# A change to a kernel

A Trainium2 kernel in Tile for eight cores. Each change is traced through the code before it is run; then its result is given, and at the end why.

## The inputs

From the reference program:

~~~python
D_MODEL = 1024
BATCH = 1
SEQ = 512
DEPTH = 2
N_META = 16
CHUNK = 64
PAD = CHUNK - N_META
CONV_K = 4
RET_HEADS = 4
RET_DK = D_MODEL // 8
RET_DV = D_MODEL // 4
RET_QK = RET_HEADS * RET_DK
RET_VW = RET_HEADS * RET_DV
ROPE_BASE = 10000.0
GDN_HEADS = 4
GDN_DK = D_MODEL // 8
GDN_DV = D_MODEL // 4
GDN_QK = GDN_HEADS * GDN_DK
GDN_VW = GDN_HEADS * GDN_DV
AB_SIZES = (RET_QK, RET_QK, RET_VW, RET_VW, GDN_QK, GDN_QK, GDN_VW, GDN_HEADS, GDN_HEADS, GDN_VW)
AB_IN = 2 * RET_QK + 2 * RET_VW + 2 * GDN_QK + 2 * GDN_VW + 2 * GDN_HEADS
AB_OUT = RET_VW + GDN_VW
SSD_DINNER = 2 * D_MODEL
SSD_HEADDIM = 64
SSD_HEADS = SSD_DINNER // SSD_HEADDIM
SSD_GROUPS = 4
SSD_HPG = SSD_HEADS // SSD_GROUPS
SSD_DSTATE = 128
SSD_GN = SSD_GROUPS * SSD_DSTATE
SSD_CONV_CH = SSD_DINNER + 2 * SSD_GN
SSD_IN = SSD_DINNER + SSD_CONV_CH + SSD_HEADS
D_FF = 4 * D_MODEL
DN_ALPHA = (2 * DEPTH) ** 0.25
DN_BETA = (8 * DEPTH) ** -0.25
N_AB = (DEPTH + 1) // 2
N_C = DEPTH // 2
~~~

The reference program's inputs, by name, type and shape, before any split over the cores:

~~~text
x: bfloat16 [1, 512, 1024]
meta_tokens: bfloat16 [16, 1024]
ab_w_in: bfloat16 [1, 1024, 6152]
ab_ret_gn_w: bfloat16 [1, 1024]
ab_conv_q: bfloat16 [1, 4, 512]
ab_conv_k: bfloat16 [1, 4, 512]
ab_conv_v: bfloat16 [1, 4, 1024]
ab_A_log: bfloat16 [1, 4]
ab_dt_bias: bfloat16 [1, 4]
ab_gdn_norm_w: bfloat16 [1, 256]
ab_w_out: bfloat16 [1, 2048, 1024]
c_w_in: bfloat16 [1, 1024, 5152]
c_conv_w: bfloat16 [1, 4, 3072]
c_conv_b: bfloat16 [1, 3072]
c_A_log: bfloat16 [1, 32]
c_dt_bias: bfloat16 [1, 32]
c_D: bfloat16 [1, 32]
c_norm_w: bfloat16 [1, 2048]
c_w_out: bfloat16 [1, 2048, 1024]
mlp_w1: bfloat16 [2, 1024, 4096]
mlp_w2: bfloat16 [2, 4096, 1024]
ln1_w: bfloat16 [2, 1024]
ln1_b: bfloat16 [2, 1024]
ln2_w: bfloat16 [2, 1024]
ln2_b: bfloat16 [2, 1024]
~~~

## The kernel

This version passes the check below. Parts that the changes do not touch are left out, as marked.

~~~python
import numpy as np
import ml_dtypes
import concourse.bass as bass
from concourse import mybir
BF = mybir.dt.bfloat16
F32 = mybir.dt.float32
ACT = mybir.ActivationFunctionType
OP = mybir.AluOpType
GROUPS = [list(range(8))]
T = 528
P = 128
V = 33
HT = 264
ALPHA = 4.0 ** 0.25
# ... lines 15 to 18 left out
def _constants():
# ... lines 20 to 31 left out
    cb = np.concatenate([eye, upper] + [m.astype(np.float64) for m in masks] + [swap, cos, sin], 1)
    cf = np.concatenate([eye, upper], 1)
    ret = []
    for h in range(4):
# ... lines 36 to 40 left out
        ret.append(np.concatenate([dec * P ** -0.5, q * P ** -0.5, k, e], 1))
    return cb.astype(ml_dtypes.bfloat16), cf.astype(np.float32), np.stack(ret).astype(np.float32)
def kernel(tc, ins, outs):
# ... lines 44 to 51 left out
    with contextlib.ExitStack() as st:
        sb = st.enter_context(tc.sbuf_pool(name="main", bufs=1))
        psctx = contextlib.ExitStack()
        pp = psctx.enter_context(tc.psum_pool(name="psum", bufs=5))
        pf = psctx.enter_context(tc.psum_pool(name="psumf", bufs=3))
        share = {"oall": "wo0", "wo1": "wo0", "hT30": "hT10", "hT31": "hT11"}
        for q in range(2):
            for nm in ("part", "rec", "hid", "yR", "yA"):
                share[f"{nm}1{q}"] = f"{nm}0{q}"
            for a_ in ("l11", "l20", "l21"):
                for nm in ("zb", "sq", "hb", "rs"):
                    share[f"{a_}{q}{nm}"] = f"l10{q}{nm}"
            share[f"l11{q}z"] = f"l10{q}z"
            share[f"l21{q}z"] = f"l20{q}z"
        def S(shape, dt, name):
            return sb.tile(shape, dt, name=name, tag=share.get(name, name))
        def PS(shape, dt=F32):
# ... lines 69 to 75 stand in the diff
        def after(i, j):
            tc.add_manual_dep(i.ins, j.ins.name, mybir.DependencyInfo(mybir.DependencyClass.NoSync, mybir.DependencyReason.DATA),
                              reason="act table order")
        def behind_arms(i):
            tc.add_manual_dep(i.ins, cmp.cond_inst.name, mybir.DependencyInfo(mybir.DependencyClass.NoSync, mybir.DependencyReason.DATA),
                              reason="behind the arms")
        def table(name, fresh=False):
            i = nc.scalar.preload_act_table_set(name)
            if not fresh:
                for u in tab["users"]:
                    after(i, u)
            tab["load"], tab["users"] = i, []
        def act(*a, **kw):
            i = nc.scalar.activation(*a, **kw)
            if a[2] in (ACT.Exp, ACT.Ln, ACT.Silu):
                if tab["load"] is not None:
                    after(i, tab["load"])
                tab["users"].append(i)
            return i
        x = ins["x"]
        l0ctx = contextlib.ExitStack()
        l0 = l0ctx.enter_context(tc.sbuf_pool(name="l0", bufs=1))
        def S0(shape, dt, name):
            return l0.tile(shape, dt, name=name)
        fctx = contextlib.ExitStack()
        fp = fctx.enter_context(tc.sbuf_pool(name="front", bufs=1))
        xt = [fp.tile([P, 1024], BF, name=f"xt{i}") for i in range(4)]
        mt = fp.tile([16, 1024], BF, name="mt")
        cb = S([P, cb_np.shape[1]], BF, "cb")
        cf = S([P, cf_np.shape[1]], F32, "cf")
        ret = S([P, 258], F32, "ret")
        nc.sync.dma_start(out=mt[:], in_=ins["meta_tokens"][:, :])
        nc.sync.dma_start(out=cb[:, 0:128], in_=id_d[:, :])
# ... lines 109 to 135 left out
        def rload(which, keys, src, each):
            r0 = nrow[which]
# ... lines 138 to 155 left out
        for nm in ("ln1_w", "ln1_b", "ln2_w", "ln2_b"):
# ... lines 157 to 162 left out
        brow = S([1, 256], BF, "brow")
# ... lines 164 to 168 left out
        def big(name, kt, src, behind=None):
            t = S([P, kt, 1024], BF, name)
            for q in range(0, kt, 4):
                i = nc.sync.dma_start(out=t[:, q:q + 4, :], in_=src.rearrange("(k p) n -> p k n", p=P)[:, q:q + 4, :])
                if behind is not None:
                    tc.add_manual_dep(i.ins, behind.ins.name, mybir.DependencyInfo(mybir.DependencyClass.Sync, mybir.DependencyReason.DATA),
                                      reason="weights behind the exchange")
            return t
        wo = [None, None]
        w1 = [None, None]
        w2 = [None, None]
# ... lines 180 to 185 left out
        wo[0] = big("wo0", 16, ins["ab_w_out"][0])
        mlpw(0)
        wc = S([P, 8, 772], BF, "wc")
        Wc = ins["c_w_in"]
        ld(wc[:, :, 256:512], Wc[0, :, bass.ds(pid * 256 + 2048, 256)])
        ld(wc[:, :, 512:640], Wc[0, :, bass.ds(grp * 128 + 4096, 128)])
        ld(wc[:, :, 640:768], Wc[0, :, bass.ds(grp * 128 + 4608, 128)])
        ld(wc[:, :, 0:256], Wc[0, :, bass.ds(pid * 256, 256)])
        ld(wc[:, :, 768:772], Wc[0, :, bass.ds(pid * 4 + 5120, 4)])
        mlpw(1)
        identb = cb[:, 0:128]
        upb = cb[:, 128:256]
        mk = {b: cb[:, 256 + 128 * n:384 + 128 * n] for n, b in enumerate(LEVELS)}
        o_ = 256 + 128 * len(LEVELS)
        swapb = cb[:, o_:o_ + 128]
        cosb = cb[:, o_ + 128:o_ + 128 + T]
        sinb = cb[:, o_ + 128 + T:o_ + 128 + 2 * T]
        identf = cf[:, 0:128]
        upf = cf[:, 128:256]
        ones_ln = S([P, P], BF, "ones_ln")
        nc.vector.memset(ones_ln[:], 1.0 / 1024)
        ones_1 = S([P, P], BF, "ones_1")
        nc.vector.memset(ones_1[:], 1.0)
        ones_256 = S([P, P], BF, "ones_256")
        nc.vector.memset(ones_256[:], 1.0 / 256)
        ones_512 = S([P, P], BF, "ones_512")
        nc.vector.memset(ones_512[:], 1.0 / 512)
        eps5 = S([P, 1], F32, "eps5")
        nc.vector.memset(eps5[:], 1e-5)
        eps6 = S([P, 1], F32, "eps6")
        nc.vector.memset(eps6[:], 1e-6)
        one = S([P, 1], F32, "one")
        nc.vector.memset(one[:], 1.0)
        cA = S([P, 32], F32, "cA")
# ... lines 220 to 226 stand in the diff
        def col(key, j=0, n=1):
            which, r = rix[key]
            return (cA if which == "A" else cB)[:, r + j:r + j + n]
        def diag(key, name, eng, S=S):
            t = S([P, 4, P], BF, name)
            eng.tensor_tensor(t[:], identb.unsqueeze(1).to_broadcast([P, 4, P]), col(key, 0, 4).unsqueeze(2).to_broadcast([P, 4, P]), OP.mult)
            return t
        hT = S([P, 8, T], BF, "hT0")
        for i in range(-1, 4):
            n = 16 if i < 0 else 128
            src = mt if i < 0 else xt[i]
            t0 = 0 if i < 0 else 16 + 128 * i
            pt = PS([P, 8, n], BF)
            for k in range(8):
                nc.tensor.transpose(pt[:, k, :], src[0:n, 128 * k:128 * k + 128], cb[0:n, 0:n])
            nc.vector.tensor_copy(hT[:, 0:4, t0:t0 + n], pt[:, 0:4])
            (nc.scalar.copy if i in (0, 2) else nc.vector.tensor_copy)(hT[:, 4:8, t0:t0 + n], pt[:, 4:8])
        fctx.close()
        table(SET6, fresh=True)
        nega = S([P, 5], F32, "nega")
        scf = S([P, 14], F32, "scf")
        tab["load"], tab["users"] = None, []
        hown = [S([P, 8, V], F32, f"hown{a}") for a in range(2)]
        for a in range(2):
            nc.vector.tensor_copy(hown[a][:], hT[:, :, bass.ds(pid * V + HT * a, V)])
        def proj(wt, c0, evac):
            for j in range(2):
                p = PF([P, 264])
                for k in range(8):
                    mm(p[:], wt[:, k, c0:c0 + 128], hT[:, k, 264 * j:264 * j + 264], start=(k == 0), stop=(k == 7))
                evac(p, j)
        def softplus(sp, x, shape, pool, nm):
            def tl(s):
                return pool.tile(shape, F32, name=nm + s)
            ab, e, l, d = tl("ab"), tl("e"), tl("l"), tl("d")
            nc.vector.scalar_tensor_tensor(ab[:], x, -1.0, x, OP.mult, OP.max)
            act(e[:], ab[:], ACT.Exp, scale=-1.0)
            act(l[:], e[:], ACT.Ln, bias=one[0:shape[0]])
            nc.vector.tensor_scalar(d[:], e[:], 1.0, 1.0 - 1e-6, OP.add, OP.subtract)
            nc.vector.reciprocal(d[:], d[:])
            nc.vector.scalar_tensor_tensor(l[:], l[:], 1e-6, d[:], OP.add, OP.mult)
            nc.vector.tensor_tensor(l[:], l[:], e[:], OP.mult)
            nc.vector.scalar_tensor_tensor(sp, x, 0.0, l[:], OP.max, OP.add)
        def conv_silu(dg, src, dst, bias=None):
# ... lines 271 to 283 left out
        def proj_pre(n, engines=(0, 1)):
            def ev(p, j):
                dst = pre[n][:, 3 + 264 * j:267 + 264 * j]
# ... lines 287 to 295 left out
        yA = [S([P, 8, 2, V], BF, f"yA0{a}") for a in range(2)]
        with tc.If(pid >= 4) as cmp:
            with tc.sbuf_pool(name="ga", bufs=1) as gp:
# ... lines 299 to 301 left out
                X = G_([P, 5, P], BF, "X")
                Y = G_([P, 5, P], BF, "Y")
# ... lines 304 to 337 left out
                pg = PS([P, 5])
                mm(pg[:], upf, g[:], start=True, stop=True)
                gc = G_([P, 5], F32, "gc")
# ... lines 341 to 357 left out
                sq = {}
# ... lines 359 to 395 left out
                eR = G_([P, T], BF, "eR")
                act(eR[:, 0:512], pR[:].rearrange("p c t -> p (c t)"), ACT.Exp)
                act(eR[:, 512:T], p16[:, 0, :], ACT.Exp)
                egl = G_([P, 4], F32, "egl")
# ... lines 400 to 490 left out
                rs = G_([P, T], F32, "rs")
                gw = G_([P, 2, T], BF, "gw")
                pms = []
                for c, (t0, n) in enumerate(CH):
                    pv = PS([P, 256])
# ... lines 496 to 509 left out
                    po = PS([P, 2, n])
# ... lines 511 to 521 left out
                for gg in range(4):
# ... lines 523 to 529 left out
                    s0 = 4 * (gg % 2)
                    nc.vector.tensor_tensor(yA[gg // 2][:, s0:s0 + 4].rearrange("p s j f -> p j s f"), o[:, :, sl].rearrange("p j (s f) -> p j s f", s=4),
                                            rs[:, sl].rearrange("p (s f) -> p s f", s=4).unsqueeze(1).to_broadcast([P, 2, 4, V]), OP.mult)
        with cmp.Else():
            with tc.sbuf_pool(name="ra", bufs=1) as rp:
# ... lines 535 to 542 left out
                for n in range(2):
                    src = pre[n]
                    t1 = R_([P, T], BF, f"rt1{n}")
# ... lines 546 to 565 left out
                for c, (t0, n) in enumerate(CH):
# ... lines 567 to 576 left out
                    po = PS([P, 2, n])
                    for j in range(2):
                        mm(po[:, j, :], vt[0:n, c, 128 * j:128 * j + 128], att[0:n, c, 0:n], start=True, stop=(c == 0))
                        if c:
                            mm(po[:, j, :], Sb[:, 128 * j:128 * j + 128], qg[:, t0:t0 + n], start=False, stop=True)
                    nc.scalar.copy(o[:, :, t0:t0 + n], po[:])
                    if c < 4:
# ... lines 584 to 587 left out
                        else:
                            nc.vector.scalar_tensor_tensor(Sf[:], Sf[:], ret[:, 257:258], psu[:], OP.mult, OP.add)
                        nc.vector.tensor_copy(Sb[:], Sf[:])
                colT(cA, rowsA, 32)
                ob = R_([P, 2, T], BF, "ob")
                nc.vector.tensor_copy(ob[:], o[:])
                gw = R_([P, 2, T], BF, "gw")
                for j in range(2):
                    nc.vector.tensor_scalar(gw[:, j, :], gS[:, j, :], col("gn", j), None, OP.mult)
                table(SET6)
                for j in range(2):
                    sl = slice(264 * j, 264 * j + 264)
# ... lines 600 to 602 left out
                    nc.vector.tensor_tensor(o[:, :, sl], o[:, :, sl], pm[:].unsqueeze(1).to_broadcast([P, 2, 264]), OP.subtract)
                    act(ob[:, :, sl], o[:, :, sl], ACT.Square)
                    pv = PS([P, 264])
                    for a in range(2):
                        mm(pv[:], ones_256[:], ob[:, a, sl], start=(a == 0), stop=(a == 1))
                    rs = R_([P, 264], F32, f"rs{j}")
                    act(rs[:], pv[:], ACT.Ln, bias=eps5[:])
                    act(rs[:], rs[:], ACT.Exp, scale=-0.5)
                    nc.vector.tensor_tensor(o[:, :, sl], o[:, :, sl], rs[:].unsqueeze(1).to_broadcast([P, 2, 264]), OP.mult)
                    nc.vector.tensor_tensor(yA[j][:].rearrange("p s j f -> p j s f"), o[:, :, sl].rearrange("p j (s f) -> p j s f", s=8),
                                            gw[:, :, sl].rearrange("p j (s f) -> p j s f", s=8), OP.mult)
# ... lines 614 to 622 stand in the diff
            return late.tile(shape, dt, name=name, tag=share.get(name, name))
        def exchange(dst, src, stream, rearrange=None, repeat=None):
            with tc.collective(replica_groups=GROUPS, shared_outs=[dst], sems=1, stream=stream) as cc:
                (recv,) = cc.sems
                inc = cc.remote_dma_broadcast_einops(dst, src, remote_sem=recv, rearrange=rearrange, repeat=repeat)
# ... lines 628 to 732 stand in the diff
            after(nc.vector.tensor_copy(scf[:, 2:14], sc[:, 2:14]), op)
            act(nega[:, 1:5], scf[:, 2:6], ACT.Exp)
            nc.vector.tensor_scalar(nega[:, 1:5], nega[:, 1:5], -1.0, None, OP.mult)
            dmx = [diag(f"mx{j}", f"dmx{j}", nc.gpsimd) for j in range(2)]
            dmB = diag("mB", "dmB", nc.gpsimd)
            dmC = diag("mC", "dmC", nc.gpsimd)
            dI = S([P, 4, P], BF, "dI")
            for a in range(4):
                nc.gpsimd.tensor_scalar(dI[:, a, :], identb, scf[:, 10 + a:11 + a], None, OP.mult)
            nb = S([P, 2], F32, "nb")
            for q, key in enumerate(("mBb", "mCb")):
                nc.vector.tensor_scalar(nb[:, q:q + 1], col(key), -1.0, None, OP.mult)
            L1.update(nb=nb, dmx=dmx, dmB=dmB, dmC=dmC, dI=dI)
        def wo1_load(q0, q1, behind):
            if wo[1] is None:
                wo[1] = S([P, 16, 1024], BF, "wo1")
            for q in range(2 * q0, 2 * q1, 2):
                i = nc.sync.dma_start(out=wo[1][:, q:q + 2, :], in_=ins["c_w_out"][0].rearrange("(k p) n -> p k n", p=P)[:, q:q + 2, :])
                tc.add_manual_dep(i.ins, behind.ins.name, mybir.DependencyInfo(mybir.DependencyClass.Sync, mybir.DependencyReason.DATA),
                                  reason="weights behind the exchange")
        sb1 = st.enter_context(tc.sbuf_pool(name="m1", bufs=1))
        sbt = st.enter_context(tc.sbuf_pool(name="m1t", bufs=3))
# ... lines 755 to 761 stand in the diff
        for n in range(4):
            nc.gpsimd.memset(mpre[n][0][:, 0:3], 0.0)
        def sink0(a, z, hb):
# ... lines 765 to 781 stand in the diff
        yM = [SL([P, 8, 2, V], BF, f"yA1{a}") for a in range(2)]
# ... lines 783 to 837 stand in the diff
                    mm(pR[:, hh, :], sel[:, r:r + 1].to_broadcast([36, P]), gT[:], start=True, stop=True)
                E = sbt.tile([C, 4, C], F32, name="mE")
                nc.vector.tensor_tensor(E[:], pR[0:C], gc[:, 4 * c:4 * c + 4].unsqueeze(2).to_broadcast([C, 4, C]), OP.subtract)
                nc.vector.tensor_copy(egl[:, c, :], pR[:, :, C - 1])
                nc.vector.tensor_scalar(E[:], E[:], 0.0, None, OP.min)
# ... lines 843 to 899 stand in the diff
                if cg == 0:
                    nc.vector.tensor_copy(Sf[:], pS[:])
                else:
# ... lines 903 to 910 stand in the diff
                        hh = 2 * j + b
                        dst = py[64 * b:64 * b + 64, C * c:C * c + C]
                        mm(dst, xt[:, c, hh, :], dI[0:C, hh, 0:C], start=True, stop=False, skip_group_check=True)
                        mm(dst, xdt[:, c, hh, :], M[c][:, hh, :], start=False, stop=(cg == 0), skip_group_check=True)
# ... lines 915 to 922 stand in the diff
            rsm = S1([P, 4, V], F32, f"rsm{a}")
            pms = PL(a, [P, 4, V])
            act(ysq[:], yk, ACT.Square)
            for gg in range(4):
                for k in range(4):
                    mm(pms[:, gg, :], ones_512[:], ysq[:, 4 * gg + k, :], start=(k == 0), stop=(k == 3))
            act(rsm[:], pms[:], ACT.Ln, bias=eps6[:])
            act(rsm[:], rsm[:], ACT.Exp, scale=-0.5)
            nc.vector.tensor_tensor(yn[:], yk, col("c_norm", 0, 16).unsqueeze(2).to_broadcast([P, 16, V]), OP.mult)
# ... lines 932 to 938 stand in the diff
            oall = oalls[:, a]
# ... lines 940 to 946 stand in the diff
            if a == 0:
                nc.sync.dma_start(out=out[0, 0:17, :], in_=oall[16:V, 0, :])
# ... lines 949 to 952 stand in the diff
~~~

## The check

Each version is built for the chip and then run in the instruction-level simulator with its race detector on. The run must end, and the outputs must be finite and agree with the reference within bounds. A version can fail by a data race, a semaphore race, a deadlock, NaN or inf, wrong values, a read of memory that it has not written, or a refusal by the build. The simulator fills memory that was never written with NaN and refuses most reads of bytes that still belong to an earlier tile. Tile gives a tile its slot at its first write; tiles of one tag take their slots in the order in which the code first writes them, while other ready work may be reordered; a deadlock over slots is found when the kernel is built. The race detector takes semaphore waits and drains, with what follows from them, as order. Queue order serves between TensorE's matmuls and transposes, except in the row-tile case below; on another engine it does not order a compute instruction's write after an earlier compute instruction's read, whatever the distance. It also counts as data races, when nothing orders them, two engines on one PSUM bank and 32-partition quadrant, reads included; two matmuls from different row tiles of one tiling mode into one bank and quadrant; and two Pool instructions in which different Q7 cores both read or both write the same 16 partitions, the cores being counted from each operand's start partition. A wait on an engine's compute instruction covers its earlier compute instructions. Most reads of SBUF or PSUM bytes last written under another tensor's name are refused, padding included.

## Change 1, to the kernel above

~~~diff
--- before.py
+++ after.py
@@ -69,7 +69,17 @@
             return pp.tile(shape, dt, name="ps", tag="ps")
         def PF(shape, dt=F32):
             return pf.tile(shape, dt, name="pf", tag="pf")
-        mm = nc.tensor.matmul
+        pe = {"on": False, "last": None}
+        def chain(i):
+            if pe["on"]:
+                if pe["last"] is not None:
+                    after(i, pe["last"])
+                pe["last"] = i
+            return i
+        def mm(*a, **kw):
+            return chain(nc.tensor.matmul(*a, **kw))
+        def transpose(*a, **kw):
+            return chain(nc.tensor.transpose(*a, **kw))
         SET6 = "natural_log_exp_and_others"
         SILU = "silu_and_others"
         tab = {"load": None, "users": []}
@@ -220,7 +230,7 @@
         cB = S([P, P], F32, "cB")
         def colT(dst, rows, n, behind=None, PS=PS):
             p = PS([P, n], BF)
-            i = nc.tensor.transpose(p[:], rows[:], cb[0:n, 0:n])
+            i = transpose(p[:], rows[:], cb[0:n, 0:n])
             if behind is not None:
                 after(i, behind)
             nc.vector.tensor_copy(dst[:], p[:])
@@ -614,9 +624,10 @@
         tab["load"], tab["users"] = None, []
         l0ctx.close()
         psctx.close()
-        lanes = [st.enter_context(tc.psum_pool(name=f"lane{a}", bufs=4)) for a in range(2)]
-        def PL(a, shape, dt=F32):
-            return lanes[a].tile(shape, dt, name=f"pl{a}", tag=f"pl{a}")
+        lanes = [[st.enter_context(tc.psum_pool(name=f"lane{a}{q}", bufs=2)) for q in "sh"] for a in range(2)]
+        pe["on"] = True
+        def PL(a, shape, dt=F32, held=0):
+            return lanes[a][held].tile(shape, dt, name=f"pl{a}{held}", tag=f"pl{a}{held}")
         late = st.enter_context(tc.sbuf_pool(name="late", bufs=1))
         sbr = st.enter_context(tc.sbuf_pool(name="rot", bufs=3))
         def SL(shape, dt, name):
@@ -628,105 +639,114 @@
                 cc.wait_inc(recv, inc, acquire=[dst])
         def alltoall(dst, src, stream):
             exchange(dst, src, stream, rearrange="R p S f -> S p R f")
-        def outproj(a, wt, yr):
-            pz = PL(a, [P, 8, V])
-            for m in range(8):
-                for k in range(16):
-                    i = mm(pz[:, m, :], wt[:, k, 128 * m:128 * m + 128], yr[:, k, :], start=(k == 0), stop=(k == 15))
-            return pz, i
         def bc8(key):
             return col(key, 0, 8).unsqueeze(2).to_broadcast([P, 8, V])
-        def layernorm(lane, pz, hprev, wkey, bkey, name, want_f32=True, marks=None):
-            zb = SL([P, 8, V], BF, name + "zb")
-            sq = SL([P, 8, V], BF, name + "sq")
-            z = SL([P, 8, V], F32, name + "z")
-            rs = SL([P, V], F32, name + "rs")
-            hb = SL([P, 8, V], BF, name + "hb")
-            pst = PL(lane, [P, 2, V])
-            nc.vector.scalar_tensor_tensor(zb[:], hprev[:], ALPHA, pz[:], OP.mult, OP.add)
-            act(sq[:], zb[:], ACT.Square)
-            nc.vector.scalar_tensor_tensor(z[:], hprev[:], ALPHA, pz[:], OP.mult, OP.add)
-            for k in range(8):
-                i0 = mm(pst[:, 0, :], ones_ln[:], zb[:, k, :], start=(k == 0), stop=(k == 7))
-            for k in range(8):
-                i1 = mm(pst[:, 1, :], ones_ln[:], sq[:, k, :], start=(k == 0), stop=(k == 7))
-            if marks is not None:
-                marks += [i0, i1]
-            act(rs[:], pst[:, 0, :], ACT.Square)
-            v1 = nc.vector.tensor_tensor(rs[:], pst[:, 1, :], rs[:], OP.subtract)
-            v2 = nc.vector.tensor_scalar(rs[:], rs[:], 0.0, None, OP.max)
-            act(rs[:], rs[:], ACT.Ln, bias=eps5[:])
-            act(rs[:], rs[:], ACT.Exp, scale=-0.5)
-            after(nc.vector.tensor_tensor(z[:], z[:], pst[:, 0:1, :].to_broadcast([P, 8, V]), OP.subtract), v2)
-            nc.vector.tensor_tensor(z[:], z[:], bc8(wkey), OP.mult)
-            nc.vector.tensor_tensor(z[:], z[:], rs[:].unsqueeze(1).to_broadcast([P, 8, V]), OP.mult)
-            nc.vector.tensor_tensor(hb[:], z[:], bc8(bkey), OP.add)
-            if want_f32:
-                nc.gpsimd.tensor_tensor(z[:], z[:], bc8(bkey), OP.add)
-            return z, hb
+        class Norm:
+            def __init__(self, lane, pz, hprev, wkey, bkey, name, want_f32=True):
+                self.wkey, self.bkey, self.want = wkey, bkey, want_f32
+                self.zb = SL([P, 8, V], BF, name + "zb")
+                self.sq = SL([P, 8, V], BF, name + "sq")
+                self.z = SL([P, 8, V], F32, name + "z")
+                self.rs = SL([P, V], F32, name + "rs")
+                self.hb = SL([P, 8, V], BF, name + "hb")
+                self.lane = lane
+                nc.vector.scalar_tensor_tensor(self.zb[:], hprev[:], ALPHA, pz[:], OP.mult, OP.add)
+                act(self.sq[:], self.zb[:], ACT.Square)
+                nc.vector.scalar_tensor_tensor(self.z[:], hprev[:], ALPHA, pz[:], OP.mult, OP.add)
+            def st0(self):
+                self.pst = PL(self.lane, [P, 2, V])
+                for k in range(8):
+                    mm(self.pst[:, 0, :], ones_ln[:], self.zb[:, k, :], start=(k == 0), stop=(k == 7))
+            def st1(self):
+                z, rs, pst, hb = self.z, self.rs, self.pst, self.hb
+                for k in range(8):
+                    mm(pst[:, 1, :], ones_ln[:], self.sq[:, k, :], start=(k == 0), stop=(k == 7))
+                act(rs[:], pst[:, 0, :], ACT.Square)
+                nc.vector.tensor_tensor(rs[:], pst[:, 1, :], rs[:], OP.subtract)
+                v2 = nc.vector.tensor_scalar(rs[:], rs[:], 0.0, None, OP.max)
+                act(rs[:], rs[:], ACT.Ln, bias=eps5[:])
+                act(rs[:], rs[:], ACT.Exp, scale=-0.5)
+                after(nc.vector.tensor_tensor(z[:], z[:], pst[:, 0:1, :].to_broadcast([P, 8, V]), OP.subtract), v2)
+                nc.vector.tensor_tensor(z[:], z[:], bc8(self.wkey), OP.mult)
+                nc.vector.tensor_tensor(z[:], z[:], rs[:].unsqueeze(1).to_broadcast([P, 8, V]), OP.mult)
+                nc.vector.tensor_tensor(hb[:], z[:], bc8(self.bkey), OP.add)
+                if self.want:
+                    nc.gpsimd.tensor_tensor(z[:], z[:], bc8(self.bkey), OP.add)
+                return z, hb
+        class Out:
+            def __init__(self, l, a, wt, yr, hprev):
+                self.l, self.a, self.wt, self.yr, self.hprev = l, a, wt, yr, hprev
+                self.pz = PL(a, [P, 8, V], held=1)
+            def op(self, m0, m1):
+                for m in range(m0, m1):
+                    for k in range(16):
+                        i = mm(self.pz[:, m, :], self.wt[:, k, 128 * m:128 * m + 128], self.yr[:, k, :], start=(k == 0), stop=(k == 15))
+                if m1 == 8:
+                    self.last = i
+                    l, a = self.l, self.a
+                    if l == 0 and a == 0:
+                        layer1_constants(i)
+                    self.n = Norm(a, self.pz, self.hprev, f"ln1_w{l}", f"ln1_b{l}", f"l1{l}{a}")
+                    self.st0 = self.n.st0
+            def st1(self, t):
+                z, hb = self.n.st1()
+                gather(t, self.a, hb)
+                return z
+        class Mlp:
+            def __init__(self, l, hT, hprev, sink):
+                self.l, self.hT, self.hprev, self.sink = l, hT, hprev, sink
+                self.hid = [SL([P, 4, HT], BF, f"hid{l}{a}") for a in range(2)]
+                self.parts = [SL([P, 8, 8, V], BF, f"part{l}{a}") for a in range(2)]
+                self.recs = [SL([P, 8, HT], BF, f"rec{l}{a}") for a in range(2)]
+                self.n = [None, None]
+            def up(self, a, m0=0, m1=4):
+                l = self.l
+                for m in range(m0, m1):
+                    p = PL(a, [P, HT], held=m % 2)
+                    for k in range(8):
+                        mm(p[:], w1[l][:, k, 128 * m:128 * m + 128], self.hT[a][:, k, :], start=(k == 0), stop=(k == 7))
+                    r = sbr.tile([P, HT], F32, name="relu")
+                    act(r[:], p[:], ACT.Relu)
+                    e = nc.vector.tensor_tensor(self.hid[a][:, m, :], r[:], r[:], OP.mult)
+                    if m == 0 and l == 0 and a == 1:
+                        wo1_load(4, 6, e)
+            def down(self, a, m0=0, m1=8):
+                l = self.l
+                for m in range(m0, m1):
+                    p = PL(a, [P, HT], held=m % 2)
+                    for k in range(4):
+                        mm(p[:], w2[l][:, k, 128 * m:128 * m + 128], self.hid[a][:, k, :], start=(k == 0), stop=(k == 3))
+                    dst = self.parts[a][:, :, m, :]
+                    src = p[:].rearrange("p (s f) -> p s f", f=V)
+                    e = (nc.vector.tensor_copy if m % 2 and (a == 0 or m == 7) else nc.scalar.copy)(dst, src)
+                    if m == 0 and l == 0 and a == 0:
+                        wo1_load(0, 4, e)
+                if m1 == 8:
+                    alltoall(self.recs[a][:], self.parts[a][:].rearrange("p s m f -> p s (m f)"), a)
+            def ident(self, a):
+                l = self.l
+                q = PL(a, [P, 8, V], held=1)
+                for r in range(8):
+                    mm(q[:].rearrange("p m f -> p (m f)"), identb, self.recs[a][:, r, :], start=(r == 0), stop=(r == 7))
+                self.n[a] = Norm(a, q, self.hprev[a], f"ln2_w{l}", f"ln2_b{l}", f"l2{l}{a}", want_f32=(l == 0))
+            def st0(self, a):
+                self.n[a].st0()
+            def st1(self, a):
+                self.sink(a, *self.n[a].st1())
+            def first(self):
+                self.up(1)
+                self.ident(0)
+                self.down(1, 0, 2)
+                self.st0(0)
+                self.down(1, 2, 3)
+                self.st1(0)
+                self.down(1, 3, 8)
         def gather(t, a, hb):
             exchange(t[a][:].rearrange("p k (r f) -> p k r f", f=V), hb[:], a, repeat="R p k f -> S p k R f")
-        def mlp(l, hT, hprev, sink, between=None):
-            hid = [SL([P, 4, HT], BF, f"hid{l}{a}") for a in range(2)]
-            parts = [SL([P, 8, 8, V], BF, f"part{l}{a}") for a in range(2)]
-            recs = [SL([P, 8, HT], BF, f"rec{l}{a}") for a in range(2)]
-            def up(a):
-                for m in range(4):
-                    p = PL(a, [P, HT])
-                    for k in range(8):
-                        last = mm(p[:], w1[l][:, k, 128 * m:128 * m + 128], hT[a][:, k, :], start=(k == 0), stop=(k == 7))
-                    r = sbr.tile([P, HT], F32, name="relu")
-                    act(r[:], p[:], ACT.Relu)
-                    e = nc.vector.tensor_tensor(hid[a][:, m, :], r[:], r[:], OP.mult)
-                    if m == 0 and l == 0 and a == 1:
-                        wo1_load(4, 6, e)
-                return last
-            def down(a, behind={}):
-                for m in range(8):
-                    p = PL(a, [P, HT])
-                    for k in range(4):
-                        i = mm(p[:], w2[l][:, k, 128 * m:128 * m + 128], hid[a][:, k, :], start=(k == 0), stop=(k == 3))
-                        if k == 0 and m in behind:
-                            after(i, behind[m])
-                    dst = parts[a][:, :, m, :]
-                    src = p[:].rearrange("p (s f) -> p s f", f=V)
-                    if m % 2 and (a == 0 or m == 7):
-                        e = nc.vector.tensor_copy(dst, src)
-                    else:
-                        e = nc.scalar.copy(dst, src)
-                    if m == 0 and l == 0 and a == 0:
-                        wo1_load(0, 4, e)
-                alltoall(recs[a][:], parts[a][:].rearrange("p s m f -> p s (m f)"), a)
-            def finish(a, behind=None):
-                q = PL(a, [P, 8, V])
-                for r in range(8):
-                    i = mm(q[:].rearrange("p m f -> p (m f)"), identb, recs[a][:, r, :], start=(r == 0), stop=(r == 7))
-                    if behind is not None:
-                        after(i, behind)
-                marks = [i]
-                sink(a, *layernorm(a, q, hprev[a], f"ln2_w{l}", f"ln2_b{l}", f"l2{l}{a}", want_f32=(l == 0), marks=marks))
-                return marks
-            up(0)
-            down(0)
-            u = up(1)
-            marks = finish(0, u)
-            down(1, {0: marks[0], 2: marks[1], 3: marks[2]})
-            finish(1, between and between())
         def send(l, yA, a):
             yR = SL([P, 8, 2 * V], BF, f"yR{l}{a}")
             alltoall(yR[:], yA[a][:].rearrange("p s j f -> p s (j f)"), a)
             return yR[:].rearrange("p r (j f) -> p (r j) f", j=2)
-        def mix_out(l, wt, yk, hprev, prep):
-            t = [SL([P, 8, HT], BF, f"hT{2 * l + 1}{a}") for a in range(2)]
-            res = []
-            for a in range(2):
-                pz, op = outproj(a, wt, prep(a, yk[a]))
-                if l == 0 and a == 0:
-                    layer1_constants(op)
-                z, hb = layernorm(a, pz, hprev[a], f"ln1_w{l}", f"ln1_b{l}", f"l1{l}{a}")
-                gather(t, a, hb)
-                res.append(z)
-            return t, res
         L1 = {}
         def layer1_constants(op):
             colT(cB, rowsB, P, op, lambda sh, dt: PL(0, sh, dt))
@@ -755,7 +775,17 @@
         C = 88
         def S1(shape, dt, name):
             return sb1.tile(shape, dt, name=name, tag=name)
-        hT1, h1 = mix_out(0, wo[0], [send(0, yA, a) for a in range(2)], hown, lambda a, yk: yk)
+        hT1 = [SL([P, 8, HT], BF, f"hT1{a}") for a in range(2)]
+        yk = [send(0, yA, a) for a in range(2)]
+        o = [Out(0, a, wo[0], yk[a], hown[a]) for a in range(2)]
+        o[0].op(0, 8)
+        o[1].op(0, 1)
+        o[0].st0()
+        o[1].op(1, 3)
+        h1 = [o[0].st1(hT1), None]
+        o[1].op(3, 8)
+        o[1].st0()
+        h1[1] = o[1].st1(hT1)
         hT2 = [SL([P, 8, HT], BF, f"hT2{a}") for a in range(2)]
         h2 = [None, None]
         mpre = [[S1([P, HT + 3], BF, f"mpre{n}{a}") for a in range(2)] for n in range(4)]
@@ -765,17 +795,13 @@
             h2[a] = z
             gather(hT2, a, hb)
         def mproj(a, n, eng):
-            p = PL(a, [P, HT])
+            p = PL(a, [P, HT], held=n % 2)
             for k in range(8):
-                i = mm(p[:], wc[:, k, 256 + 128 * n:384 + 128 * n], hT2[a][:, k, :], start=(k == 0), stop=(k == 7))
+                mm(p[:], wc[:, k, 256 + 128 * n:384 + 128 * n], hT2[a][:, k, :], start=(k == 0), stop=(k == 7))
             e = (nc.vector.tensor_copy if eng == 0 else nc.scalar.copy)(mpre[n][a][:, 3:HT + 3], p[:])
             if a == 0:
                 nc.gpsimd.tensor_copy(mpre[n][1][:, 0:3], mpre[n][0][:, HT:HT + 3])
-            return i, e
-        def front():
-            mproj(0, 2, 0)
-            return mproj(0, 3, 1)[0]
-        mlp(0, hT1, h1, sink0, front)
+            return e
         dmx, dmB, dmC, dI, nb = (L1[q] for q in ("dmx", "dmB", "dmC", "dI", "nb"))
         Sb = [S1([P, 256], BF, f"mSb{c}") for c in range(5)]
         Sf = S1([P, 4, 64], F32, "mSf")
@@ -783,55 +809,62 @@
         def mixer(a):
             def t1(shape, dt, name):
                 return S1(shape, dt, f"{name}{a}")
-            def PM(shape, dt=F32):
-                return PL(a, shape, dt)
+            def PM(shape, dt=F32, held=0):
+                return PL(a, shape, dt, held)
             def sig(t):
                 act(t, t, ACT.Ln, bias=one[0:t.shape[0]])
                 act(t, t, ACT.Exp, scale=-1.0)
-            pdt = PM([C, 3, 4])
-            for c in range(3):
-                for k in range(8):
-                    mm(pdt[:, c, :], hT2[a][:, k, C * c:C * c + C], wc[:, k, 768:772], start=(k == 0), stop=(k == 7))
-            dtr = t1([C, 3, 4], F32, "dtr")
-            nc.vector.tensor_tensor(dtr[:], pdt[:], scf[0:C, 6:10].unsqueeze(1).to_broadcast([C, 3, 4]), OP.add)
             dt = t1([C, 3, 4], F32, "dt")
-            softplus(dt[:], dtr[:], [C, 3, 4], sb1, f"ms{a}")
             g = t1([C, 12], F32, "mg")
-            nc.vector.tensor_tensor(g[:].rearrange("p (c h) -> p c h", c=3), dt[:], nega[0:C, 1:5].unsqueeze(1).to_broadcast([C, 3, 4]), OP.mult)
-            if a:
-                mproj(a, 2, 0)
-                mproj(a, 3, 1)
-            pg = PM([C, 12])
-            mm(pg[:], upf[0:C, 0:C], g[:], start=True, stop=True)
             gc = t1([C, 12], F32, "mgc")
-            nc.vector.tensor_copy(gc[:], pg[:])
             g3 = t1([C, 3, 12], BF, "g3")
             gr = t1([C, 12], F32, "gr")
-            nc.vector.tensor_copy(g3[:, 0, :], gc[:])
-            nc.vector.tensor_tensor(gr[:], gc[:], g3[:, 0, :], OP.subtract)
-            nc.vector.tensor_copy(g3[:, 1, :], gr[:])
-            nc.vector.tensor_tensor(g3[:, 2, :], gr[:], g3[:, 1, :], OP.subtract)
-            pgT = PM([36, C], BF)
-            nc.tensor.transpose(pgT[:], g3[:].rearrange("p a b -> p (a b)"), identb[0:C, 0:C])
             gT = t1([36, C], BF, "gT")
-            nc.vector.tensor_copy(gT[:], pgT[:])
             Bf, Cf = t1([P, HT], BF, "Bf"), t1([P, HT], BF, "Cf")
-            tb = sbt.tile([P, 768], F32, name="mtmp")
-            pbc = []
-            for q, dg in enumerate((dmB, dmC)):
-                p = PM([P, HT])
-                for k in range(4):
-                    mm(p[:], dg[:, k, :], mpre[2 + q][a][:, k:k + HT], start=(k == 0), stop=(k == 3))
-                act(tb[:, HT * q:HT * q + HT], p[:], ACT.Exp, scale=-1.0, bias=nb[:, q:q + 1])
-                pbc.append(p)
-            sig(tb[:, 0:2 * HT])
-            for q, (dst, key) in enumerate(((Bf, "mBb"), (Cf, "mCb"))):
-                nc.vector.scalar_tensor_tensor(dst[:], pbc[q][:], col(key), tb[:, HT * q:HT * q + HT], OP.add, OP.mult)
             egl = t1([P, 3, 4], F32, "megl")
             w2d = t1([C, 3, 4], F32, "mw2d")
             eR = [t1([P, 4, C], BF, f"eR{c}") for c in range(3)]
             M = [t1([C, 4, C], BF, f"M{c}") for c in range(3)]
-            for c in range(3):
+            xt, xdt, xdd = (t1([C, 3, 4, 64], BF, nm) for nm in ("xt", "xdt", "xdd"))
+            Bt = t1([C, 3, P], BF, "Bt")
+            GT = t1([C, 3, C], BF, "GT")
+            zS = t1([P, 2, HT], BF, "zS")
+            H = {}
+            def d():
+                pdt = PM([C, 3, 4])
+                for c in range(3):
+                    for k in range(8):
+                        mm(pdt[:, c, :], hT2[a][:, k, C * c:C * c + C], wc[:, k, 768:772], start=(k == 0), stop=(k == 7))
+                dtr = t1([C, 3, 4], F32, "dtr")
+                nc.vector.tensor_tensor(dtr[:], pdt[:], scf[0:C, 6:10].unsqueeze(1).to_broadcast([C, 3, 4]), OP.add)
+                softplus(dt[:], dtr[:], [C, 3, 4], sb1, f"ms{a}")
+                nc.vector.tensor_tensor(g[:].rearrange("p (c h) -> p c h", c=3), dt[:], nega[0:C, 1:5].unsqueeze(1).to_broadcast([C, 3, 4]), OP.mult)
+            def gg():
+                pg = PM([C, 12])
+                mm(pg[:], upf[0:C, 0:C], g[:], start=True, stop=True)
+                nc.vector.tensor_copy(gc[:], pg[:])
+                nc.vector.tensor_copy(g3[:, 0, :], gc[:])
+                nc.vector.tensor_tensor(gr[:], gc[:], g3[:, 0, :], OP.subtract)
+                nc.vector.tensor_copy(g3[:, 1, :], gr[:])
+                nc.vector.tensor_tensor(g3[:, 2, :], gr[:], g3[:, 1, :], OP.subtract)
+            def gt():
+                pgT = PM([36, C], BF)
+                transpose(pgT[:], g3[:].rearrange("p a b -> p (a b)"), identb[0:C, 0:C])
+                nc.vector.tensor_copy(gT[:], pgT[:])
+            def conv(q):
+                p = PM([P, HT], held=1)
+                if q == 0:
+                    H["tb"] = sbt.tile([P, 768], F32, name="mtmp")
+                tb = H["tb"]
+                for k in range(4):
+                    mm(p[:], (dmB, dmC)[q][:, k, :], mpre[2 + q][a][:, k:k + HT], start=(k == 0), stop=(k == 3))
+                act(tb[:, HT * q:HT * q + HT], p[:], ACT.Exp, scale=-1.0, bias=nb[:, q:q + 1])
+                H[q] = p
+                if q:
+                    sig(tb[:, 0:2 * HT])
+                    for q, (dst, key) in enumerate(((Bf, "mBb"), (Cf, "mCb"))):
+                        nc.vector.scalar_tensor_tensor(dst[:], H[q][:], col(key), tb[:, HT * q:HT * q + HT], OP.add, OP.mult)
+            def decay(c):
                 pR = PM([P, 4, C])
                 for hh in range(4):
                     r = 4 * c + hh
@@ -843,57 +876,60 @@
                 if a or c:
                     act(eR[c][:], pR[:], ACT.Exp)
                 act(M[c][:], E[:], ACT.Exp)
-            nc.vector.tensor_tensor(w2d[:].rearrange("p c h -> p (c h)"), egl[0:C].rearrange("p c h -> p (c h)"), gc[:], OP.subtract)
-            act(w2d[:], w2d[:], ACT.Exp)
-            act(egl[:], egl[:], ACT.Exp)
-            e0 = mproj(a, 0, 1)[1]
-            mproj(a, 1, 0)
-            if a == 0:
-                wo1_load(6, 8, e0)
-            xt, xdt, xdd = (t1([C, 3, 4, 64], BF, nm) for nm in ("xt", "xdt", "xdd"))
-            tx = sbt.tile([P, 768], F32, name="mtmp")
-            px = [PM([C, 2, 2, P]), PM([C, 1, 2, P])]
-            for c in range(3):
-                p = px[c // 2][:, c % 2]
-                mm(p.rearrange("p a b -> p (a b)"), ones_1[0:1, 0:C], brow[:], start=True, stop=False, skip_group_check=True)
-                for j in range(2):
-                    for k in range(4):
-                        mm(p[:, j, :], mpre[j][a][:, C * c + k:C * c + k + C], dmx[j][:, k, :], start=False, stop=(k == 3), skip_group_check=True)
-            act(tx[0:C, 0:512], px[0][:].rearrange("p c a b -> p (c a b)"), ACT.Exp, scale=-1.0)
-            act(tx[0:C, 512:768], px[1][:].rearrange("p c a b -> p (c a b)"), ACT.Exp, scale=-1.0)
-            sig(tx[0:C, :])
-            nc.vector.tensor_tensor(xt[:, 0:2].rearrange("p c a b -> p (c a b)"), px[0][:].rearrange("p c a b -> p (c a b)"), tx[0:C, 0:512], OP.mult)
-            nc.vector.tensor_tensor(xt[:, 2:3].rearrange("p c a b -> p (c a b)"), px[1][:].rearrange("p c a b -> p (c a b)"), tx[0:C, 512:768], OP.mult)
-            nc.vector.tensor_tensor(xdt[:], xt[:], dt[:].unsqueeze(3).to_broadcast([C, 3, 4, 64]), OP.mult)
-            for c in range(3 - a):
-                nc.gpsimd.tensor_tensor(xdd[:, c], xdt[:, c], w2d[:, c, :].unsqueeze(2).to_broadcast([C, 4, 64]), OP.mult)
-            pBt = PM([C, 3, P], BF)
-            for c in range(3):
-                nc.tensor.transpose(pBt[:, c, :], Bf[:, C * c:C * c + C], identb)
-            Bt = t1([C, 3, P], BF, "Bt")
-            nc.vector.tensor_copy(Bt[:], pBt[:])
-            pG = PM([C, 3, C])
-            for c in range(3):
-                mm(pG[:, c, :], Bf[:, C * c:C * c + C], Cf[:, C * c:C * c + C], start=True, stop=True)
-            GT = t1([C, 3, C], BF, "GT")
-            nc.vector.tensor_tensor(GT[:], pG[:], upb[0:C, 0:C].unsqueeze(1).to_broadcast([C, 3, C]), OP.mult)
-            for c in range(3):
-                nc.vector.tensor_tensor(M[c][:], M[c][:], GT[:, c, :].unsqueeze(1).to_broadcast([C, 4, C]), OP.mult)
-                if a or c:
-                    (nc.gpsimd if c < 2 else nc.vector).tensor_tensor(eR[c][:], eR[c][:], Cf[:, C * c:C * c + C].unsqueeze(1).to_broadcast([P, 4, C]), OP.mult)
-            zS = t1([P, 2, HT], BF, "zS")
-            tz = sbt.tile([P, 768], F32, name="mtmp")
-            pz = []
-            for n in range(2):
-                p = PM([P, HT])
+                if c == 2:
+                    nc.vector.tensor_tensor(w2d[:].rearrange("p c h -> p (c h)"), egl[0:C].rearrange("p c h -> p (c h)"), gc[:], OP.subtract)
+                    act(w2d[:], w2d[:], ACT.Exp)
+                    act(egl[:], egl[:], ACT.Exp)
+            def convx(u):
+                if u == 0:
+                    H["tx"] = sbt.tile([P, 768], F32, name="mtmp")
+                tx = H["tx"]
+                n = 2 - u
+                px = PM([C, n, 2, P], held=1)
+                for c in range(2 * u, 2 * u + n):
+                    p = px[:, c % 2]
+                    mm(p.rearrange("p a b -> p (a b)"), ones_1[0:1, 0:C], brow[:], start=True, stop=False, skip_group_check=True)
+                    for j in range(2):
+                        for k in range(4):
+                            mm(p[:, j, :], mpre[j][a][:, C * c + k:C * c + k + C], dmx[j][:, k, :], start=False, stop=(k == 3), skip_group_check=True)
+                t = tx[0:C, 512 * u:512 * u + 256 * n]
+                pv = px[:].rearrange("p c a b -> p (c a b)")
+                cs = slice(2 * u, 2 * u + n)
+                act(t, pv, ACT.Exp, scale=-1.0)
+                sig(t)
+                nc.vector.tensor_tensor(xt[:, cs].rearrange("p c a b -> p (c a b)"), pv, t, OP.mult)
+                nc.vector.tensor_tensor(xdt[:, cs], xt[:, cs], dt[:, cs].unsqueeze(3).to_broadcast([C, n, 4, 64]), OP.mult)
+                for c in range(2 * u, min(2 * u + n, 3 - a)):
+                    nc.gpsimd.tensor_tensor(xdd[:, c], xdt[:, c], w2d[:, c, :].unsqueeze(2).to_broadcast([C, 4, 64]), OP.mult)
+            def bt():
+                pBt = PM([C, 3, P], BF)
+                for c in range(3):
+                    transpose(pBt[:, c, :], Bf[:, C * c:C * c + C], identb)
+                nc.vector.tensor_copy(Bt[:], pBt[:])
+                pG = PM([C, 3, C])
+                for c in range(3):
+                    mm(pG[:, c, :], Bf[:, C * c:C * c + C], Cf[:, C * c:C * c + C], start=True, stop=True)
+                nc.vector.tensor_tensor(GT[:], pG[:], upb[0:C, 0:C].unsqueeze(1).to_broadcast([C, 3, C]), OP.mult)
+                for c in range(3):
+                    nc.vector.tensor_tensor(M[c][:], M[c][:], GT[:, c, :].unsqueeze(1).to_broadcast([C, 4, C]), OP.mult)
+                    if a or c:
+                        (nc.gpsimd if c < 2 else nc.vector).tensor_tensor(eR[c][:], eR[c][:], Cf[:, C * c:C * c + C].unsqueeze(1).to_broadcast([P, 4, C]), OP.mult)
+            def zp(n):
+                if n == 0:
+                    H["tz"] = sbt.tile([P, 768], F32, name="mtmp")
+                tz = H["tz"]
+                p = PM([P, HT], held=1)
                 for k in range(8):
                     mm(p[:], wc[:, k, 128 * n:128 * n + 128], hT2[a][:, k, :], start=(k == 0), stop=(k == 7))
                 act(tz[:, HT * n:HT * n + HT], p[:], ACT.Exp, scale=-1.0)
-                pz.append(p)
-            sig(tz[:, 0:2 * HT])
-            for n in range(2):
-                nc.vector.tensor_tensor(zS[:, n, :], pz[n][:], tz[:, HT * n:HT * n + HT], OP.mult)
-            for c in range(3 - a):
+                H[f"z{n}"] = p
+                if n:
+                    sig(tz[:, 0:2 * HT])
+                    for n in range(2):
+                        nc.vector.tensor_tensor(zS[:, n, :], H[f"z{n}"][:], tz[:, HT * n:HT * n + HT], OP.mult)
+            def state(c):
+                if c > 2 - a:
+                    return
                 cg = 3 * a + c
                 pS = PM([P, 4, 64])
                 mm(pS[:].rearrange("p a b -> p (a b)"), Bt[:, c, :], xdd[:, c].rearrange("p a b -> p (a b)"), start=True, stop=True)
@@ -903,8 +939,8 @@
                     nc.vector.tensor_tensor(Sf[:], Sf[:], egl[:, c, :].unsqueeze(2).to_broadcast([P, 4, 64]), OP.mult)
                     nc.vector.tensor_tensor(Sf[:], Sf[:], pS[:], OP.add)
                 nc.scalar.copy(Sb[cg][:], Sf[:].rearrange("p a b -> p (a b)"))
-            for j in range(2):
-                py = PM([P, HT])
+            def out(j):
+                py = PM([P, HT], held=j)
                 for c in range(3):
                     cg = 3 * a + c
                     for b in range(2):
@@ -915,8 +951,14 @@
                         if cg:
                             mm(dst, Sb[cg - 1][:, 64 * hh:64 * hh + 64], eR[c][:, hh, :], start=False, stop=True, skip_group_check=True)
                 nc.vector.tensor_tensor(yM[a][:, :, j, :], py[:].rearrange("p (s f) -> p s f", s=8), zS[:, j, :].rearrange("p (s f) -> p s f", s=8), OP.mult)
-            return send(1, yM, a)
-        yk = [mixer(a) for a in range(2)]
+            st = {"d": d, "g": gg, "t": gt, "B": lambda: conv(0), "C": lambda: conv(1), "x": lambda: convx(0), "w": lambda: convx(1),
+                  "T": bt, "z": lambda: zp(0), "Z": lambda: zp(1), "y": lambda: out(0), "Y": lambda: out(1)}
+            for n, e in ((0, 1), (1, 0), (2, 0), (3, 1)):
+                st[f"p{n}"] = lambda n=n, e=e: mproj(a, n, e)
+            for c in range(3):
+                st[f"r{c}"] = lambda c=c: decay(c)
+                st[f"s{c}"] = lambda c=c: state(c)
+            return st
         def group_norm(a, yk):
             ysq = sb1.tile([P, 16, V], BF, name="ysq", tag=f"zS{a}")
             yn = sb1.tile([P, 16, V], BF, name="yn", tag=f"xt{a}")
@@ -932,7 +974,46 @@
             nc.vector.tensor_tensor(yn[:].rearrange("p (g k) f -> p g k f", g=4), yn[:].rearrange("p (g k) f -> p g k f", g=4),
                                     rsm[:].unsqueeze(2).to_broadcast([P, 4, 4, V]), OP.mult)
             return yn
-        hT3, h3 = mix_out(1, wo[1], yk, h2, group_norm)
+        mix = [mixer(a) for a in range(2)]
+        def run(a, names):
+            for nm in names.split():
+                mix[a][nm]()
+        ml = Mlp(0, hT1, h1, sink0)
+        ml.up(0)
+        ml.down(0)
+        ml.first()
+        run(0, "p2 d p3")
+        ml.ident(1)
+        run(0, "p0")
+        ml.st0(1)
+        run(0, "p1")
+        ml.st1(1)
+        run(0, "B C g x t r0 w r1 r2 z T Z")
+        run(1, "d p2")
+        run(0, "s0")
+        run(1, "p3")
+        run(0, "s1")
+        run(1, "p0")
+        run(0, "s2")
+        run(1, "p1")
+        run(0, "y Y")
+        yk = [send(1, yM, 0), None]
+        run(1, "B C g x t r0 w r1 r2 z")
+        yn = group_norm(0, yk[0])
+        run(1, "T Z")
+        hT3 = [SL([P, 8, HT], BF, f"hT3{a}") for a in range(2)]
+        o0 = Out(1, 0, wo[1], yn, h2[0])
+        o0.op(0, 2)
+        run(1, "s0")
+        o0.op(2, 5)
+        run(1, "s1")
+        o0.op(5, 8)
+        run(1, "y Y")
+        yk[1] = send(1, yM, 1)
+        o0.st0()
+        h3 = [o0.st1(hT3), None]
+        o1 = Out(1, 1, wo[1], group_norm(1, yk[1]), h2[1])
+        o1.op(0, 8)
         out = outs[0]
         oalls = S([V, 2, 8, 1024], BF, "oall")
         def sink1(a, z, hb):
@@ -940,7 +1021,7 @@
             orow = SL([V, 1024], BF, f"orow{a}")
             po = PL(a, [P, 8, P], BF)
             for k in range(8):
-                nc.tensor.transpose(po[0:V, k, :], hb[:, k, :], identb)
+                transpose(po[0:V, k, :], hb[:, k, :], identb)
             for g in range(2):
                 (nc.scalar.copy if g else nc.vector.tensor_copy)(orow[:, 512 * g:512 * g + 512], po[0:V, 4 * g:4 * g + 4].rearrange("p k f -> p (k f)"))
             exchange(oall, orow[:], a, repeat="R p f -> S p R f")
@@ -949,4 +1030,14 @@
                 nc.sync.dma_start(out=out[0, 17:248, :].rearrange("(r p) f -> p r f", p=V), in_=oall[:, 1:8, :])
             else:
                 nc.sync.dma_start(out=out[0, 248:512, :].rearrange("(r p) f -> p r f", p=V), in_=oall)
-        mlp(1, hT3, h3, sink1)
+        ml = Mlp(1, hT3, h3, sink1)
+        ml.up(0, 0, 1)
+        o1.st0()
+        ml.up(0, 1, 2)
+        h3[1] = o1.st1(hT3)
+        ml.up(0, 2, 4)
+        ml.down(0)
+        ml.first()
+        ml.ident(1)
+        ml.st0(1)
+        ml.st1(1)
~~~

### Trace

1. The hunks in order, facts only.
 - `mm` and `transpose` become wrappers. With `pe["on"]` each TensorE instruction gets a NoSync edge to the previous one, which fixes PE order to code order.
 - `colT` uses the `transpose` wrapper.
 - `lanes` changes from two pools of 4 banks to four pools of 2 (`lane{a}s`, `lane{a}h`). `PL` picks one by `held`, with tags `pl00`, `pl01`, `pl10`, `pl11`.
 - `outproj`, `layernorm`, `mlp` and `mix_out` become the classes `Norm`, `Out` and `Mlp`, cut into stages `op`, `st0`, `st1`, `up`, `down` and `ident`.
 - Layer 0's out-projection is written out with `o[0]` and `o[1]` interleaved.
 - `mproj` takes `held=n % 2` and returns only the evacuation; `front` is removed.
 - `mixer` becomes a dictionary of stages: d, g, t, B, C, p0 to p3, r0 to r2, x, w, T, z, Z, s0 to s2, y, Y. Tiles such as `dt`, `gc`, `w2d`, `egl` and `M` are declared up front.
 - `wo1_load(6, 8, e0)` disappears from the mixer.
 - The tail is a hand-written schedule of `run(a, "...")` calls; the second MLP is scheduled likewise.

2. PSUM space. Four pools with 2 bufs give 4 × 2 = 8 banks, the whole of the Trainium skill's 8 banks per partition. The widest shapes are `[P, 4, C]` F32 = 4·88·4 = 1408 bytes, `[P, HT]` = 1056, `[C, 2, 2, P]` F32 = 2048 and `[P, 8, P]` BF = 2048. Each fits one 2 KiB bank.

3. Could the fixed PE order lock the two-slot pools? On lane 0 held=1, `o[0].pz` is read by the `Norm` constructor inside `op(0, 8)`, so it is released without a later PE instruction. In `up` and `down` the tiles alternate between the pools and each has its own evacuation. `ident` takes one held slot, and its readers are in the `Norm` constructor.

4. Mixer slots on lane 0 held=1. B takes one slot and C the other. Both are last read by the two `scalar_tensor_tensor` lines inside `conv(1)`, which need only the B and C matmuls. Then x takes B's slot, w takes C's, z takes x's and Z takes w's. The z tile is held until Z, and Z's slot is w's, freed by `xt[:, cs]` of `convx(1)`. No PE instruction that comes later in the chain is needed for any release, so no cycle appears.

5. Lane 0 held=0: g, t, r0, r1, r2, then pBt and pG, s0 to s2 and y, each evacuated by its own stage. `pst` is written in `st0` and read in `st1`; on lane 1 nothing else of held=0 comes between `ml.st0(1)` and `ml.st1(1)`. In `Mlp.first`, the stages between `st0(0)` and `st1(0)` are on lane 1. Closed.

6. In `Mlp(1)`, `ml.up(0, 0, 1)` runs before `o1.st0()`, on lane 0, while `o1` is on lane 1. `hT3[0]` was gathered by `o0.st1(hT3)`. Order is sound.

7. Accumulation groups. `st0` closes column 0 with `stop` before `st1` starts column 1 in that bank. The Trainium skill's PSUM page says `first_mm` clears bits and not data, so the finished column 0 stays. The convx tile keeps the earlier form: the bias matmul starts over 256 columns and the convolution accumulates on it.

8. Now who writes each hoisted mixer tile before its first read, following `run(0, "p2 d p3")`, p0, p1, then `"B C g x t r0 w r1 r2 z T Z"`.
 - `dt`: written in d by `softplus(dt[:], ...)`, read in x. Good.
 - `g`: written in d, read in g. `gc`, `g3`: written in g, read in t and r.
 - `gT`: written in t, read in r0. Good.
 - `Bf`, `Cf`: written in C, read in T. `M`, `eR`: written in r0 to r2, multiplied in T. Good.
 - `zS`: written in Z, read in y.
 - `mpre[0][0]` and `mpre[1][0]`: written in p0 and p1 before x. Good.

9. `w2d` next. The only writer is in `decay`, under `if c == 2:`: `nc.vector.tensor_tensor(w2d[:]..., egl[0:C]..., gc[:], OP.subtract)`, then `act(w2d[:], w2d[:], ACT.Exp)`. So w2d is first written in stage r2.
 The readers are in `convx(u)`: `nc.gpsimd.tensor_tensor(xdd[:, c], xdt[:, c], w2d[:, c, :]...)`.
 For lane 0, x is `convx(0)`: n = 2, c runs over `range(0, min(2, 3))` = 0, 1. Those two reads are traced fourth in the list, after g. Stage w is `convx(1)`: n = 1, c = 2, one more read, traced before r1 and r2.
 All three reads of `w2d` come before the first write in code order.

10. Could something else make it right? Is a dependency on the later write possible? Dependencies follow access history, so the read traced first has no writer to wait on. The later write becomes a write after a read, which places it behind the reads. Do the bytes come from an earlier tile of that name? The tag is `mw2d0`, from `f"{name}{a}"`, in the one-buffer pool `m1`, used once per lane. The previous text wrote `w2d` after its three-chunk loop and before `xdd`; that order is lost. Lane 1 repeats it: `run(1, "B C g x t r0 w r1 r2 z")`, with c = 0, 1 in x.

11. How does that show? `w2d` is read before it has a first write, hence before it has a slot under its own name. The read is met as a read of bytes not written under this tensor's name. The refused read is met at the instruction itself, before NaN can spread to an output.

12. Remaining places. `egl` is written per chunk in r0 to r2 and exponentiated in r2; `state(1)` and `state(2)` read it afterwards. The tags `zS0` and `xt0` are reused by `group_norm(0, ...)` after `run(0, "y Y")`, so their old readers are traced first. `mtmp` with 3 bufs holds tb, tx, tz in turn. The removed `wo1_load(6, 8, e0)` leaves a question: the printed calls are `wo1_load(0, 4, e)` and `wo1_load(4, 6, e)`, covering `wo[1]` rows 0 to 11 of 16. `Out(1, ...)` reads k = 0 to 15, so rows 12 to 15 have no printed load. `wo1` has its tag shared with `wo0`, so those bytes still belong to `wo0`: a second read of bytes not written under this name, met later.

13. Forecast. Two faults of the same kind are certain on every schedule: `w2d` read in x and w before r2 writes it, met first, and `wo[1]` rows 12 to 15 read without a printed load. Slots, banks and PE order show no fault ahead of them. The expected failure is a read of memory that was never written.

Verdict before the run: it reads memory that it has not written, or goes out of bounds (chance of passing: 3 in 100).

### Result

The version read memory that it had not written, or went out of bounds.

~~~text
concourse.bass_interp.WorkerFailure: Worker process crashed during simulation: 1 (exit code 1), 4 (exit code 1), 5 (exit code 1)
Worker 1 raised RuntimeError: Attempt to read data for sbuf tensor mw2d0_1696 (id: 170) accessed memory that's uninitialized
(The other workers' errors are in this exception's `raised`, and on stderr.)
~~~

## Trying a fix

Step 9 found it: `mw2d0` is lane 0's `w2d`, which `convx` reads before stage r2 writes it; worker 1's message shows that read. The `xdd` products belong after that write. Step 12's missing `wo1_load(6, 8, ...)` is restored behind `mproj(0, 0, ...)`.

~~~diff
--- before.py
+++ after.py
@@ -802,4 +802,6 @@
             if a == 0:
                 nc.gpsimd.tensor_copy(mpre[n][1][:, 0:3], mpre[n][0][:, HT:HT + 3])
+                if n == 0:
+                    wo1_load(6, 8, e)
             return e
         dmx, dmB, dmC, dI, nb = (L1[q] for q in ("dmx", "dmB", "dmC", "dI", "nb"))
@@ -880,4 +882,6 @@
                     nc.vector.tensor_tensor(w2d[:].rearrange("p c h -> p (c h)"), egl[0:C].rearrange("p c h -> p (c h)"), gc[:], OP.subtract)
                     act(w2d[:], w2d[:], ACT.Exp)
+                    for b in range(3 - a):
+                        nc.gpsimd.tensor_tensor(xdd[:, b], xdt[:, b], w2d[:, b, :].unsqueeze(2).to_broadcast([C, 4, 64]), OP.mult)
                     act(egl[:], egl[:], ACT.Exp)
             def convx(u):
@@ -900,6 +904,4 @@
                 nc.vector.tensor_tensor(xt[:, cs].rearrange("p c a b -> p (c a b)"), pv, t, OP.mult)
                 nc.vector.tensor_tensor(xdt[:, cs], xt[:, cs], dt[:, cs].unsqueeze(3).to_broadcast([C, n, 4, 64]), OP.mult)
-                for c in range(2 * u, min(2 * u + n, 3 - a)):
-                    nc.gpsimd.tensor_tensor(xdd[:, c], xdt[:, c], w2d[:, c, :].unsqueeze(2).to_broadcast([C, 4, 64]), OP.mult)
             def bt():
                 pBt = PM([C, 3, P], BF)
~~~

In both lanes x and w precede r2, so `xdt` and `w2d` are both written before the moved products, and stages s0 to s2 follow in lane 0, s0 and s1 in lane 1. The load fills the last four of 16 slices after the last use of `wo0`. No tile is added. The remaining risk is a race in the new fixed TensorE order that the early stop hid; the traced slots close, so passing is likely. Chance of passing: 85 in 100.

The patched version passed the check.

The run confirms that the patched version passes; it was not run on a chip. The patch cures the fault, and the moved products add no order beyond what the data need, since each `xdd` product needs `w2d`. The restored load does carry a manual dependency on the evacuation of `mproj(0, 0, ...)`, as it did before the change. The schedule strings stay as they were, and only the products leave `x` and `w`. They could also stand at the start of `bt`, which runs after r2 in both lanes. No run tested the hunk with `wo1_load(6, 8, e)` alone, so it is not proven.

## Why change 1 failed

Tile derives dependencies from access history: a read traced before the first write has no producer to wait for, and the later write is ordered behind it. That rule comes from the language and the code. Before the change, straight-line code kept the exponential of `w2d` ahead of its readers.

A chip would be harmed: the Pool engine would multiply by whatever bytes lay there, and the running state through `xdd` and `pS` would be wrong (not run).

The trace in hindsight. The forecast was right, and by the real cause: step 9 decided it by setting the writer in r2 against the readers in x and w. Step 11's refused read came. Step 12's doubt about `wo[1]` is supported by the printed calls, and the patched version restores `wo1_load(6, 8, e)`; no run shows that fault by itself. Step 12's "`state(1)` and `state(2)` read it afterwards" holds for lane 0 only: on lane 1 `state(0)` and `state(1)` read `egl`, and `state(2)` returns at `if c > 2 - a`; the verdict does not rest on it.

To carry over. When straight-line code is cut into named stages run from a schedule string, list for each shared tile the stage that first writes the bytes in use and check that every other stage that reads them is called later, over all the strings in call order; also match every removed load call to a replacement, or show that nothing reads what it loaded.
